# A change to a kernel

A Trainium2 kernel in raw Bass. Each change is traced through the code before it is run; then its result is given, and at the end why.

## The inputs

From the reference program:

~~~python
D_MODEL = 1024
BATCH = 1
SEQ = 256
DEPTH = 1
SSD_EXPAND = 2
SSD_D_INNER = SSD_EXPAND * D_MODEL
SSD_HEAD_DIM = 64
SSD_HEADS = SSD_D_INNER // SSD_HEAD_DIM
SSD_GROUPS = 4
SSD_HEADS_PER_GROUP = SSD_HEADS // SSD_GROUPS
SSD_STATE = 128
SSD_CONV = 4
SSD_CHUNK = 128
SSD_CONV_CH = SSD_D_INNER + 2 * SSD_GROUPS * SSD_STATE
SSD_DT_MIN = 0.001
SSD_DT_MAX = 0.1
DA_HEAD_DIM = 64
DA_HEADS = D_MODEL // (2 * DA_HEAD_DIM)
DA_V_DIM = 2 * DA_HEAD_DIM
DA_WIDTH = DA_HEADS * 2 * DA_HEAD_DIM
Q_BLOCK = 128
N_BRANCH = 2
D_FF = 2816
EPS = 1e-6
IN_SIZES = [SSD_D_INNER, SSD_CONV_CH, SSD_HEADS, DA_WIDTH, DA_WIDTH, DA_WIDTH, N_BRANCH * D_MODEL]
D_IN_PROJ = sum(IN_SIZES)
IN_SPLITS = np.cumsum(IN_SIZES)[:-1].tolist()
ROPE_THETA = 10000.0
BLOCK = 128
HEAD_DIM = 64
SWA_HEADS = 8
SWA_KV_HEADS = 2
SWA_GROUP = SWA_HEADS // SWA_KV_HEADS
WINDOW = 128
MLA_HEADS = 8
MLA_NOPE_DIM = 64
MLA_ROPE_DIM = 32
MLA_V_DIM = 64
MLA_QK_DIM = MLA_NOPE_DIM + MLA_ROPE_DIM
def setup_inputs(seed=0):
    out = dict(first_inputs(seed))
    for name, value in second_inputs(seed + 1).items():
        if name != "x":
            out[name + "_2"] = value
    return out
def setup_inputs(seed=0):
    import zlib
    import numpy as np
    out = dict(_drawn_inputs(seed))
    spreads = {}
    factors = {'gate_b': 8.0,
     'ssd_conv_b': 3.617,
     'ffn2_post_g': 3.24,
     'mix_norm_g_2': 8.0,
     'swa_sinks_2': 61.656,
     'q_norm_g_2': 8.0,
     'kv_norm_g_2': 8.0,
     'ffn_norm_g_2': 5.275,
     'final_norm_g_2': 8.237}
    for name, (base, spread) in spreads.items():
        noise = np.random.default_rng([zlib.crc32(name.encode()), seed]).standard_normal(out[name].shape)
        drawn = base * np.exp(spread * noise) if base else spread * noise
        out[name] = __import__('jax').numpy.asarray(drawn.astype(out[name].dtype))
    for name, factor in factors.items():
        out[name] = (out[name] * factor).astype(out[name].dtype)
    return out
~~~

## The kernel

This version passes the check below. Parts that the changes do not touch are left out, as marked.

~~~python
import math
from contextlib import ExitStack
import numpy as np
import concourse.bass as bass
from concourse import mybir
ALU = mybir.AluOpType
ACT = mybir.ActivationFunctionType
AX = mybir.AxisListType
F32 = mybir.dt.float32
F32R = mybir.dt.float32r
BF16 = mybir.dt.bfloat16
P = 128
D = 1024
KD = D // P
NT = 2
# ... lines 16 to 19 left out
HIDE = -1e30
SSD_INNER, SSD_GROUPS, SSD_HEADS, SSD_P, SSD_N = 2048, 4, 32, 64, 128
HPG = SSD_HEADS // SSD_GROUPS
# ... lines 23 to 27 left out
SWA_HEADS, SWA_KV, HD = 8, 2, 64
MLA_HEADS, NOPE, ROPE, MLA_V = 8, 64, 32, 64
MLA_QK = NOPE + ROPE
Q_RANK, KV_RANK = 384, 256
# ... lines 32 to 64 left out
C_Q = C_DT + SSD_HEADS
# ... lines 66 to 76 left out
WIDTH = {U_XZ + 2: KD * SSD_HEADS}
# ... lines 78 to 102 left out
GC = {}
# ... lines 104 to 108 left out
ROW = dict(dt_bias=0, a_log=32, skip=64, sinks=96)
N_ROWS = ROW["sinks"] + SWA_HEADS
def tables():
    r, c = np.arange(P)[:, None], np.arange(P)[None, :]
    hide = lambda keep: np.where(keep, 0.0, HIDE)
    causal = hide(r >= c)
    near = np.where(r >= c, r - c, -HIDE)
    cols = dict(
        ident=np.eye(P), upto=r <= c, after=r > c,
# ... lines 118 to 124 stand in the diff
        ang = (np.arange(TOK, dtype=np.float32)[:, None] * inv[None, :].astype(np.float32)).astype(np.float32)
        for f, fn in (("cos", np.cos), ("sin", np.sin)):
            t = fn(ang.astype(np.float64)).astype(np.float32)
            cols[f"{f}_{name}"] = t.reshape(NT, P, dim // 2).transpose(1, 0, 2).reshape(P, -1)
    at, n = {}, 0
    for k, v in cols.items():
        at[k] = (n, n + v.shape[1])
        n += v.shape[1]
    return np.concatenate([np.asarray(v, np.float32) for v in cols.values()], 1), at, n
TABLES, T_AT, N_TABLES = tables()
class Steps:
    def __init__(self, eng, sem):
        self.eng, self.sem, self.n = eng, sem, 0
    def inc(self, ins):
        self.n += 1
        ins.then_inc(self.sem, 1)
        return self.n
    def wait(self):
        self.eng.wait_ge(self.sem, self.n)
    def link(self, ins):
        self.inc(ins)
        self.wait()
def program(nc, w, out):
    with ExitStack() as ctx:
        def sb(name, shape, dt=F32):
            return ctx.enter_context(nc.sbuf_tensor(name, shape, dt))
        def sem(name):
            return ctx.enter_context(nc.semaphore(name))
        WL = sb("WL", [P, RING, UNIT], F32R)
        RAW = nc.alloc_sbuf_tensor_at("RAW", [P, RING, UNIT], F32, offset=nc.sbuf_base - 4 * RING * UNIT)
        WH = sb("WH", [P, RING, UNIT], F32R)
        H = sb("H", [P, NT, D])
        XN = sb("XN", [P, NT, D])
        XTH = sb("XTH", [P, KD, TOK], F32R)
        XTL = sb("XTL", [P, KD, TOK], F32R)
        KTH = sb("KTH", [P, 1024], F32R)
        KTL = sb("KTL", [P, 1024], F32R)
        SCAN = nc.alloc_sbuf_tensor_at("SCAN", [P, 2048], F32, offset=nc.sbuf_base - 2 * 4 * 1024)
        BUF1 = sb("BUF1", [P, NT, 2048])
        BUF2 = sb("BUF2", [P, NT, 2048])
        QK = sb("QK", [P, 8, 2, TOK])
        V = sb("V", [P, NT, D])
        GAIN = sb("GAIN", [P, 2048])
        SCR = sb("SCR", [P, 3072])
# ... lines 169 to 176 stand in the diff
        EX = sb("EX", [P, 2, NT, SSD_HEADS])
        SM = sb("SM", [P, 40])
        ACC = ctx.enter_context(nc.psum_tensor("ACC", [P, 4, 512], F32))
        PS = [ACC[:, i, :] for i in range(4)]
        PS += [ctx.enter_context(nc.psum_tensor(f"PS{i}", [P, 512], F32)) for i in range(4, 8)]
        def tab(name):
            return TAB[:, T_AT[name][0]:T_AT[name][1]]
        SUBLN = COLS[:, GC["subln"]:GC["subln"] + 1]
        IDENT, UPTO, AFTER = tab("ident"), tab("upto"), tab("after")
        BT = XN[:, 0, :].rearrange("p (g t) -> p g t", g=SSD_GROUPS)
# ... lines 187 to 194 stand in the diff
        HS = SCR[:, 512:1024].rearrange("p (t c) -> p t c", t=NT)
        TB = SCR[:, 1024:2048]
        MB = SCR[:, 0:2048].rearrange("p (b c) -> p b c", b=4)
        SMAP = SCR[:, 0:768].rearrange("p (m k) -> p m k", m=2)
        ATT = SCR[:, 768:1152]
        PT = SCR[:, 1152:1536]
        SQJ = SCR[:, 1536:1792]
        PROJ = BUF1[:].rearrange("p t c -> p (t c)")[:, 0:NT * PJ].rearrange("p (t c) -> p t c", t=NT)
        QM = SCR[:, 0:1536].rearrange("p (t h c) -> p t h c", t=NT, h=MLA_HEADS)
        KM = SCR[:, 1536:3072].rearrange("p (t h c) -> p t h c", t=NT, h=MLA_HEADS)
# ... lines 205 to 208 left out
        GPRE = SCR[:, 2048:3072]
# ... lines 210 to 212 left out
        raw = [sem(f"weights_loaded{i}") for i in range(RING)]
        w_hi, w_lo, w_used = sem("weights_hi"), sem("weights_lo"), sem("weights_used")
        x_loaded = [sem(f"x_loaded{t}") for t in range(NT)]
        loaded, tab_loaded, stored = sem("loaded"), sem("tables_loaded"), sem("stored")
        lam_loaded = sem("lam_loaded")
        gain_loaded, gpre_loaded, tile_half = map(sem, ("gain_loaded", "pre_gain_loaded", "first_tile_of_pair"))
        chunk_half = sem("chunk_half")
        act_steps, dve_steps, pool_steps = sem("act_steps"), sem("dve_steps"), sem("pool_steps")
        rstd_ok, xn_ok, xn_turned, xt_hi, xt_lo = map(sem, ("rstd_ok", "xn_ok", "xn_turned", "xt_hi", "xt_lo"))
        ident_loaded = sem("ident_loaded")
        swa_half = sem("swa_branch_half")
        gate0_kept = sem("gate0_kept")
        branch_half = sem("branch_half")
        h_turned = sem("hidden_turned")
        gate_ok, h_ready, hT_hi, hT_lo = map(sem, ("gate_ok", "hidden_ready", "hidden_hi", "hidden_lo"))
        y_sq, y_rs, h_done = map(sem, ("y_squares", "y_rstd", "h_done"))
# ... lines 229 to 239 stand in the diff
        lam_dot, lam_exp, lam_ok = map(sem, ("lam_dot", "lam_exp", "lam_ok"))
        scores, s_ready, p_exp, attn_ok, p_turned, p_kept, pv, o_kept, o_sq, o_rs, o_ok = map(
            sem, ("scores", "scores_masked", "probs", "attn_ok", "probs_turned", "probs_kept", "pv", "o_kept",
                  "o_squares", "o_rstd", "o_ok"))
        g_logit, gates_ok, merged, acc_read = map(sem, ("gate_logits", "gates_ok", "merged", "acc_read"))
        proj_kept, lat_rs, lat_ok, lat_turned, lat_hi, lat_lo, q_kept, kv_kept = map(
            sem, ("proj_kept", "lat_rstd", "lat_ok", "lat_turned", "lat_hi", "lat_lo", "q_kept", "kv_kept"))
        swa_roped, kdup_ok, swa_turned, swa_kept, mla_roped, kcat_ok, g2_kept, mla_turned, mla_kept = map(
            sem, ("swa_roped", "kdup_ok", "swa_turned", "swa_kept", "mla_roped", "kcat_ok", "gate2_kept",
                  "mla_turned", "mla_kept"))
        sc2, s2_ready, p2_exp, p2_turned, p2_kept, pv2, o2_kept, gates2 = map(
            sem, ("scores2", "scores2_masked", "probs2", "probs2_turned", "probs2_kept", "pv2", "o2_kept", "gates2"))
# ... lines 252 to 270 left out
        def _(sp):
            def load(c, src, wide, at=0, total=None):
                s = slot(c)
                rows = src.shape[0] // P
# ... lines 275 to 277 left out
                sp.dma_start(RAW[:, s, 0:rows * total].rearrange("p (k c) -> p k c", c=total)[:, :, at:at + wide],
# ... lines 279 to 287 left out
            def ffn_loads(u0, gate, up, down):
                for n, (kind, j) in enumerate(FF):
                    if kind == "d":
                        load(u0 + n, down[j * 256:(j + 1) * 256, :], D)
                    else:
                        gate_up(u0 + n, "ab".index(kind), j, gate, up)
                    if u0 == U_FFN1 and n == 0:
                        sp.dma_start(H[:, 1, :], x_in[:, 1, :]).then_inc(x_loaded[1], 16)
                    if u0 == U_FFN1 and n == 1:
                        sp.dma_start(TAB[:, P:], w["tables"][:, P:]).then_inc(tab_loaded, 16)
                        sp.dma_start(COLS[:], w["cols"]).then_inc(loaded, 16)
                        sp.dma_start(ROWS[:], w["rows"].partition_broadcast(P)).then_inc(loaded, 16)
# ... lines 300 to 310 left out
            sp.dma_start(IDENT, w["tables"][:, 0:P]).then_inc(ident_loaded, 16)
# ... lines 312 to 342 left out
        def _(act):
            own = Steps(act, act_steps)
            splits = iter(range(U_END))
            def split_hi():
# ... lines 347 to 351 left out
                nc.scalar.activation(WH[:, s, 0:n], RAW[:, s, 0:n], ACT.Copy).then_inc(w_hi, 1)
            def rsqrt(dst, src, n, signal, eps_scale=1.0 / D):
                own.wait()
                own.link(nc.scalar.activation(dst, src, ACT.Ln, scale=eps_scale, bias=EPS))
                nc.scalar.activation(dst, dst, ACT.Exp, scale=-0.5).then_inc(signal, 1)
# ... lines 357 to 359 left out
            def h_rstd(n, t):
# ... lines 361 to 367 left out
                nc.scalar.activation(RS[:, t:t + 1], RS[:, t:t + 1], ACT.Exp, scale=-0.5).then_inc(rstd_ok, 1)
            def xn_hi(n, t):
                for q in range(2):
                    act.wait_ge(xn_turned, 4 * n + 2 * t + q + 1)
                    nc.scalar.activation(XTH[:, 4 * q:4 * q + 4, t * P:(t + 1) * P],
                                         PS[6 + q][:].rearrange("p (k c) -> p k c", k=4), ACT.Copy).then_inc(xt_hi, 1)
            def chunk_tile(a, b, t):
                act.wait_ge(w_used, b + 1) if t else act.wait_ge(chunk_half, CHUNK[a] + 1)
            def ffn(f, u0):
                n0 = FF_STEPS * f
                def hidden_hi(j):
                    act.wait_ge(h_turned, n0 + j + 1)
                    nc.scalar.activation(KTH[:, half_of(j)], PS[6][:], ACT.Copy).then_inc(hT_hi, 1)
# ... lines 381 to 398 left out
            def y_rstd(m, unit, t, half):
# ... lines 400 to 405 left out
                nc.scalar.activation(RS[:, 8 + t:9 + t], RS[:, 8 + t:9 + t], ACT.Exp, scale=-0.5,
                                     bias=math.log(0.5) if half else 0.0).then_inc(y_rs, 1)
# ... lines 408 to 424 left out
            def kt_hi(n, prev_unit, scale=1.0):
                act.wait_ge(k_turned, n + 1)
                act.wait_ge(w_used, prev_unit)
                nc.scalar.activation(KTH[:, half_of(n)], PS[7][:], ACT.Copy, scale=scale).then_inc(k_hi, 1)
            def products(n0, u0, n, scale=1.0, turned=False):
                for j in range(n):
                    if j or not turned:
                        if j == 2:
                            act.wait_ge(tile_half, HALF[u0])
                        kt_hi(n0 + j, u0 + j - 1, scale)
# ... lines 435 to 449 left out
            def z_silu(n, a, b):
                for t in range(NT):
                    chunk_tile(a, b, t)
                    nc.scalar.activation(BUF2[:, t, n * 512:(n + 1) * 512], PS[4 + t][:], ACT.Silu).then_inc(z_kept, 1)
            for m, (kind, n, h) in enumerate(XZ):
                c = U_XZ + m
                if kind == "x":
                    act.wait_ge(w_used, c + 1)
                    if n:
                        act.wait_ge(conv_silu, n)
                    for f in range(2):
                        j = 2 * n + f
                        tap = GC["conv_w"] + 3 * XBC_TILES + j
                        ins = nc.scalar.activation(CONV[:, f * TOK:(f + 1) * TOK],
                                                   PS[n % 2][:, f * TOK:(f + 1) * TOK], ACT.Identity,
                                                   scale=COLS[:, tap:tap + 1],
                                                   bias=COLS[:, GC["conv_b"] + j:GC["conv_b"] + j + 1])
# ... lines 467 to 469 left out
                    if n < 8:
                        if n:
                            act.wait_ge(x_turned, n)
                        nc.scalar.activation(XSIL, CONV, ACT.Silu).then_inc(conv_silu, 1)
                    else:
                        nc.scalar.activation(BC[:, (n - 8) * 512:(n - 7) * 512], CONV, ACT.Silu).then_inc(conv_silu, 1)
                elif kind == "z":
# ... lines 477 to 482 stand in the diff
                    act.wait_ge(dt_abs, 1)
                    own.wait()
                    nc.scalar.activation(DT[:, 1, :], DT[:, 1, :], ACT.Exp).then_inc(dt_exp, 1)
                    act.wait_ge(lam_dot, 1)
                    nc.scalar.activation(SM[:, 36:38], SM[:, 36:38], ACT.Exp).then_inc(lam_exp, 1)
# ... lines 488 to 494 stand in the diff
                split_hi()
                if n == 13:
                    for t in range(NT):
                        chunk_tile(U_GATE0, U_GATE0 + 1, t)
                        nc.scalar.activation(BUF1[:, t, 0:512], PS[gate_bank(0, t)][:], ACT.Copy).then_inc(gate0_kept, 1)
                elif n == 12:
                    pass
                elif n < 8:
                    act.wait_ge(w_used, u + 1)
                    nc.scalar.activation(QK[:, 2 * (n % 4):2 * (n % 4) + 2, n // 4, :],
                                         PS[5 - n % 2][:].rearrange("p (f t) -> p f t", f=2),
                                         ACT.Copy).then_inc(qkv_kept, 1)
                elif n % 2:
                    for t in range(NT):
                        chunk_tile(u - 1, u, t)
                        nc.scalar.activation(V[:, t, (n - 9) * 256:(n - 7) * 256], PS[v_bank(n // 2 - 4, t)][:],
                                             ACT.Copy).then_inc(qkv_kept, 1)
            qkv(U_QKV)
            u = U_QKV + 1
# ... lines 514 to 528 stand in the diff
                        act.wait_ge(ssd_st, n + 1)
                        nc.scalar.activation(STATE, PS[6][:], ACT.Copy).then_inc(state_ok, 1)
                    act.wait_ge(y_gated, n + 1)
                    act.wait_ge(ssd_m, min(r + 1, 8)) if r < 8 else None
                    own.inc(nc.scalar.activation(T1, Y, ACT.Square, accum_out=SS[:, 4:5]))
                    rsqrt(RS[:, 4:5], SS[:, 4:5], n + 1, y_rms, 1.0 / GW)
                for _u in range(beside(r)):
                    qkv(u)
                    u += 1
            kt_hi(0, 0)
            for h in range(9):
                if h:
                    act.wait_ge(p_turned, h)
                    nc.scalar.activation(PT, PS[6][:, 0:384], ACT.Copy).then_inc(p_kept, 1)
                if h < 8:
# ... lines 544 to 547 left out
                    for m in range(2):
                        for i, ks in enumerate((slice(0, P), slice(P, 3 * P))):
                            n = 2 * i + m
                            ins = nc.scalar.activation(SMAP[:, m, ks], SMAP[:, m, ks], ACT.Exp, scale=0.125,
                                                       bias=SM[:, 4 + n:5 + n], accum_out=SM[:, 8 + n:9 + n])
                            if i == 0:
                                own.inc(ins)
                        ins.then_inc(p_exp, 1)
                if h:
                    act.wait_ge(o_kept, h)
                    for i in range(NT):
                        own.wait()
                        own.inc(nc.scalar.activation(SQJ[:, i * P:(i + 1) * P], XN[:, i, (h - 1) * P:h * P], ACT.Square,
# ... lines 561 to 579 left out
            for q in range(6):
                split_hi()
                if q % 2:
                    for t in range(NT):
                        chunk_tile(U_IN2 + q - 1, U_IN2 + q, t)
                        nc.scalar.activation(PROJ[:, t, q // 2 * IN2_W:(q // 2 + 1) * IN2_W],
                                             PS[in2_bank(q // 2, t)][:, 0:IN2_W], ACT.Copy).then_inc(proj_kept, 1)
                if q == 3:
                    own.wait()
                    act.wait_ge(proj_kept, 4)
                    for t in range(NT):
                        own.inc(nc.scalar.activation(XN[:, t, 0:Q_RANK], PROJ[:, t, LAT0:LAT0 + Q_RANK], ACT.Square,
                                                     scale=Q_RANK ** -0.5, accum_out=SS[:, t:t + 1]))
                        own.inc(nc.scalar.activation(XN[:, t, Q_RANK:Q_RANK + KV_RANK],
                                                     PROJ[:, t, LAT0 + Q_RANK:KR0], ACT.Square,
                                                     scale=KV_RANK ** -0.5, accum_out=SS[:, 2 + t:3 + t]))
                    rsqrt(RS[:, 0:4], SS[:, 0:4], 1, lat_rs, 1.0)
            def g2(n):
                split_hi()
                if n % 2:
                    for t in range(NT):
                        chunk_tile(g2_unit(n - 1), g2_unit(n), t)
                        nc.scalar.activation(BUF2[:, t, n // 2 * 512:(n // 2 + 1) * 512], PS[t][:],
                                             ACT.Copy).then_inc(g2_kept, 1)
            for j in range(3):
                act.wait_ge(lat_turned, 1 + j // 2)
                ins = nc.scalar.activation(KTH[:, j * TOK:(j + 1) * TOK],
                                           PS[6 + j // 2][:, (j % 2) * TOK:(j % 2 + 1) * TOK], ACT.Copy,
                                           scale=COLS[:, GC["q_lat"] + j:GC["q_lat"] + j + 1])
# ... lines 609 to 611 left out
            def swa_keep(r):
                act.wait_ge(swa_turned, r + 1)
                dst = GAIN[:, r * 512:(r + 1) * 512]
                nc.scalar.activation(dst, PS[(6, 4, 6)[r]][:], ACT.Copy).then_inc(swa_kept, 1)
# ... lines 616 to 623 left out
            for j in range(2):
                ins = nc.scalar.activation(KTH[:, j * TOK:(j + 1) * TOK], PS[7][:, j * TOK:(j + 1) * TOK], ACT.Copy,
                                           scale=COLS[:, GC["kv_lat"] + j:GC["kv_lat"] + j + 1])
# ... lines 627 to 633 left out
            for b in range(4):
                nc.scalar.activation(V[:, b // 2, (b % 2) * 512:(b % 2 + 1) * 512], PS[2 + b][:],
                                     ACT.Copy).then_inc(kv_kept, 1)
            for r in range(9):
                if r == 8:
                    kt_hi(16, U_OSWA - 1)
                if r < 8:
                    act.wait_ge(mla_turned, r + 1)
                    nc.scalar.activation(QK[0:MLA_QK, r, :, :], PS[7][0:MLA_QK, :].rearrange("p (a t) -> p a t", a=2),
                                         ACT.Copy).then_inc(mla_kept, 1)
                if r:
                    for a in range(2):
                        act.wait_ge(p2_turned, 2 * (r - 1) + a + 1)
                        nc.scalar.activation(PT2[a], PS[4 + a][:, 0:384], ACT.Copy).then_inc(p2_kept, 1)
                if r < 6:
                    g2(2 + r)
                if r < 8:
                    for a in range(2):
                        act.wait_ge(s2_ready, 2 * r + a + 1)
                        scale = (HD ** -0.5, MLA_QK ** -0.5)[a]
                        for i in range(NT):
                            p = SC[a][:, i * P:i * P + P * (i + 1)]
                            ins = nc.scalar.activation(p, p, ACT.Exp, scale=scale, bias=SM[:, 2 * a + i:2 * a + i + 1],
                                                       accum_out=SM[:, 4 + 2 * a + i:5 + 2 * a + i])
                            if a == 0 or i == 0:
                                own.inc(ins)
                        if a == 0:
                            ins = nc.scalar.activation(SM[:, 8:10], SM[:, 0:2], ACT.Exp,
                                                       bias=ROWS[:, ROW["sinks"] + r:ROW["sinks"] + r + 1])
# ... lines 663 to 683 left out
        def _(pool):
            def gain(name, n=1):
                pool.dma_start(GAIN[:, 0:n * D], w[name].partition_broadcast(P)).then_inc(gain_loaded, 16)
            def pre_gain(name):
                pool.dma_start(GPRE, w[name].partition_broadcast(P)).then_inc(gpre_loaded, 16)
            pre_gain("ffn1_pre_g")
            gain("ffn1_post_g")
            pool.wait_ge(xn_ok, 4)
            pre_gain("mix_pre_g")
            pool.wait_ge(h_done, NT)
# ... lines 694 to 712 stand in the diff
                nc.gpsimd.tensor_tensor(Y.rearrange("p (h c) -> p h c", h=HPG),
                                        BUF1[:, c, g * GW:(g + 1) * GW].rearrange("p (h c) -> p h c", h=HPG),
                                        skip.unsqueeze(2).to_broadcast([P, HPG, SSD_P]), ALU.mult).then_inc(skip_ok, 1)
            pool.wait_ge(ys_ok, 8)
            gain("gate_b", 2)
            pre_gain("ffn2_pre_g")
            pool.wait_ge(g_logit, 8)
# ... lines 720 to 725 left out
            for t in range(NT):
                ins = nc.gpsimd.tensor_copy(
                    KDUP[:, t], PROJ[:, t, KA0:VA0].rearrange("p (j c) -> p j c", j=SWA_KV).unsqueeze(2)
                    .to_broadcast([P, SWA_KV, 2, HD]))
# ... lines 730 to 735 left out
        def _(dve):
            own = Steps(dve, dve_steps)
            tt, ts, stt = nc.vector.tensor_tensor, nc.vector.tensor_scalar, nc.vector.scalar_tensor_tensor
            splits = iter(range(U_END))
            def split_lo():
# ... lines 741 to 745 left out
                tt(WL[:, s, 0:n], RAW[:, s, 0:n], WH[:, s, 0:n].bitcast(F32), ALU.subtract).then_inc(w_lo, 1)
            def xn(n, t):
                dve.wait_ge(rstd_ok, NT * n + t + 1)
                dve.wait_ge(gpre_loaded, 16 * (n + 1))
                for q in range(2):
                    a = slice(q * 512, (q + 1) * 512)
                    stt(XN[:, t, a], H[:, t, a], RS[:, t:t + 1], GPRE[:, a], ALU.mult, ALU.mult).then_inc(xn_ok, 1)
            def xn_lo(n, t):
                for q in range(2):
                    dve.wait_ge(xt_hi, 4 * n + 2 * t + q + 1)
                    a = (slice(None), slice(4 * q, 4 * q + 4), slice(t * P, (t + 1) * P))
                    tt(XTL[a], PS[6 + q][:].rearrange("p (k c) -> p k c", k=4), XTH[a].bitcast(F32),
                       ALU.subtract).then_inc(xt_lo, 1)
            def ffn(f, u0):
                n0 = FF_STEPS * f
                def hidden_lo(j):
                    dve.wait_ge(hT_hi, n0 + j + 1)
                    tt(KTL[:, half_of(j)], PS[6][:], KTH[:, half_of(j)].bitcast(F32), ALU.subtract).then_inc(hT_lo, 1)
                for j in range(FF_STEPS):
# ... lines 765 to 769 left out
                    for t in range(NT):
                        dve.wait_ge(gate_ok, 2 * (n0 + j) + t + 1)
                        tt(HS[:, t, :], PS[4 + t][:, 256:512], SG[:, t, :], ALU.mult).then_inc(h_ready, 1)
# ... lines 773 to 780 left out
            def y_gain(m, unit, t):
# ... lines 782 to 784 left out
                own.inc(tt(TB,
                           ACC[:, 2 * t:2 * t + 2, :].rearrange("p b c -> p (b c)"), GAIN[:, 0:D], ALU.mult))
            def residual(m, t):
                dve.wait_ge(y_rs, NT * post_no[m] + t + 1)
                own.wait()
                stt(H[:, t, :], TB, RS[:, 8 + t:9 + t], H[:, t, :],
                    ALU.mult, ALU.add).then_inc(h_done, 1)
            def add_h(m, unit, t):
                dve.wait_ge(tile_half, HALF[unit - 1]) if t == 0 else dve.wait_ge(w_used, unit + 1)
                for h in range(2):
                    s = H[:, t, h * 512:(h + 1) * 512]
                    ins = tt(s, PS[2 * t + h][:], s, ALU.add)
                    ins.then_inc(h_done, 1) if h else own.inc(ins)
# ... lines 798 to 818 left out
            def kt_lo(n, scale=None):
                dve.wait_ge(k_hi, n + 1)
                if scale is None:
                    ins = tt(KTL[:, half_of(n)], PS[7][:], KTH[:, half_of(n)].bitcast(F32), ALU.subtract)
                else:
                    ins = stt(KTL[:, half_of(n)], PS[7][:], scale, KTH[:, half_of(n)].bitcast(F32), ALU.mult, ALU.subtract)
# ... lines 825 to 827 left out
            def products(n0, u0, n, scale=None, turned=False):
                for j in range(n):
                    if j or not turned:
                        kt_lo(n0 + j, scale)
# ... lines 832 to 838 left out
            xn(0, 0)
            xn_lo(0, 0)
            split_lo()
            xn(0, 1)
            split_lo()
            xn_lo(0, 1)
            split_lo()
# ... lines 846 to 853 stand in the diff
            def x_keep(m):
                dve.wait_ge(x_turned, m + 1)
                nc.vector.tensor_copy(
                    BUF1[:, :, m * 256:(m + 1) * 256].rearrange("p t (f c) -> p f t c", f=2),
                    PS[6 + m % 2][:].rearrange("p (f t c) -> p f t c", f=2, t=NT)).then_inc(x_kept, 1)
            def step_sizes(c):
                dve.wait_ge(w_used, U_XZ + 3)
                bias = ROWS[:, ROW["dt_bias"]:ROW["dt_bias"] + 32].unsqueeze(1).to_broadcast([P, NT, 32])
                tt(DT[:, 0, :].rearrange("p (t h) -> p t h", t=NT),
                   PS[2][:].rearrange("p (t c) -> p t c", t=NT)[:, :, 0:32], bias, ALU.add).then_inc(dt_raw, 1)
                dve.wait_ge(dt_raw, 1)
                stt(DT[:, 1, :], DT[:, 0, :], -1.0, DT[:, 0, :], ALU.mult, ALU.min).then_inc(dt_abs, 1)
                own.link(ts(DT[:, 0, :], DT[:, 0, :], 0.0, None, ALU.max))
                dve.wait_ge(lam_loaded, 16)
                lam = XDT[:, 0:256].rearrange("p (a b c) -> p a b c", a=2, b=2)
                T1L = T1[:, 0:128].rearrange("p (a c) -> p a c", a=2)
                own.link(tt(T1L, lam[:, :, 0, :], lam[:, :, 1, :], ALU.mult))
                nc.vector.tensor_reduce(SM[:, 36:38], T1L, AX.X, ALU.add).then_inc(lam_dot, 1)
                split_lo()
                dve.wait_ge(dt_exp, 1)
                e, y, z, q = DT[:, 1, :], DT[:, 2, :], DT[:, 3, :], DT[:, 4, :]
                own.link(ts(y, e, 2.0, None, ALU.add))
                own.link(nc.vector.reciprocal(y, y))
                own.link(tt(y, y, e, ALU.mult))
                own.link(tt(z, y, y, ALU.mult))
                own.link(ts(q, z, 1.0 / 15, None, ALU.mult))
                for d in (13, 11, 9, 7, 5, 3):
                    own.link(stt(q, q, 1.0 / d, z, ALU.add, ALU.mult))
                own.link(stt(q, q, 1.0, y, ALU.add, ALU.mult))
                own.link(stt(DT[:, 2, :], q, 2.0, DT[:, 0, :], ALU.mult, ALU.add))
                stt(DT[:, 3, :].rearrange("p (t h) -> p t h", t=NT), DT[:, 2, :].rearrange("p (t h) -> p t h", t=NT), -1.0,
                    DT[:, 5, 0:32].unsqueeze(1).to_broadcast([P, NT, 32]), ALU.mult, ALU.mult).then_inc(a_ok, 1)
                dve.wait_ge(lam_exp, 1)
                own.link(tt(SM[:, 38:39], SM[:, 37:38], SM[:, 36:37], ALU.subtract))
                ts(SM[:, 39:40], SM[:, 38:39], -LAM_INIT, None, ALU.add).then_inc(lam_ok, 1)
                dve.wait_ge(lam_ok, 1)
                own.link(ts(ROWS[:, ROW["dt_bias"]:ROW["dt_bias"] + 8], ROWS[:, ROW["sinks"]:ROW["sinks"] + 8], -1.0, None, ALU.mult))
            for m, (kind, n, h) in enumerate(XZ):
                c = U_XZ + m
                if kind == "dt":
                    step_sizes(c)
                    continue
                if kind == "x":
                    dve.wait_ge(conv_1, n + 1)
                    for back in (1, 2, 3):
                        for f in range(2):
                            j = GC["conv_w"] + (CONV_K - 1 - back) * XBC_TILES + 2 * n + f
                            dst = CONV[:, f * TOK + back:(f + 1) * TOK]
                            ins = stt(dst, PS[n % 2][:, f * TOK:(f + 1) * TOK - back], COLS[:, j:j + 1], dst,
# ... lines 903 to 905 left out
                            else:
                                own.inc(ins)
                        if back < 3:
                            own.wait()
                    if 1 <= n <= 8:
                        x_keep(n - 1)
                split_lo()
# ... lines 913 to 920 stand in the diff
                return ap.rearrange("p (h c) -> p h c", h=HPG)
            def heads_bc(ap):
                return ap.unsqueeze(2).to_broadcast([P, HPG, SSD_P])
            split_lo()
            for r in range(9):
                if r < 8:
                    g, c = divmod(r, 2)
                    xs = BUF1[:, c, g * GW:(g + 1) * GW]
                    hs = slice(c * 32 + g * HPG, c * 32 + (g + 1) * HPG)
                    if r:
                        dve.wait_ge(ssd_y, r)
                    own.link(tt(by_head(XDT), by_head(xs), heads_bc(DT[:, 2, hs]), ALU.mult))
                    if c == 0:
                        tt(by_head(XDEC), by_head(XDT), heads_bc(EX[:, 1, c, g * HPG:(g + 1) * HPG]),
                           ALU.mult).then_inc(xdec_ok, 1)
                if r:
# ... lines 937 to 939 left out
                    dve.wait_ge(ssd_y, r)
                    own.link(tt(Y, PS[3][:], Y, ALU.add))
                    if c:
                        dve.wait_ge(ssd_st, r)
                        own.link(tt(by_head(T1), by_head(PS[6][:]),
                                    heads_bc(EX[:, 0, c, g * HPG:(g + 1) * HPG]), ALU.mult))
                        own.link(tt(Y, Y, T1, ALU.add))
# ... lines 947 to 958 stand in the diff
                else:
                    def g0(n):
                        return n // 2
                for _u in range(beside(r)):
                    split_lo()
            kt_lo(0)
            slopes = [2.0 ** (-8.0 * (h + 1) / DA_HEADS) for h in range(DA_HEADS)]
# ... lines 966 to 970 left out
            for h in range(9):
                if h < 8:
# ... lines 973 to 978 left out
                    for m in range(2):
                        own.inc(stt(SMAP[:, m, :], tab("dist"), f, PS[4 + m][:, 0:384], ALU.mult, ALU.add))
                    own.wait()
                    own.inc(nc.vector.tensor_reduce(SM[:, 0:2], SMAP[:, :, 0:P], AX.X, ALU.max))
                    own.link(nc.vector.tensor_reduce(SM[:, 2:4], SMAP[:, :, P:3 * P], AX.X, ALU.max))
                    ts(SM[:, 4:8], SM[:, 0:4], -0.125, None, ALU.mult).then_inc(s_ready, 1)
# ... lines 985 to 988 left out
                if h < 8:
                    dve.wait_ge(p_exp, 2 * (h + 1))
                    own.link(nc.vector.reciprocal(SM[:, 12:16], SM[:, 8:12]))
                    own.link(ts(SM[:, 16:20], SM[:, 12:16], SM[:, 39:40], None, ALU.mult))
                    if h:
                        dve.wait_ge(p_turned, h)
                    own.inc(ts(ATT[:, 0:P], SMAP[:, 0, 0:P], SM[:, 12:13], None, ALU.mult))
                    own.link(ts(ATT[:, P:3 * P], SMAP[:, 0, P:3 * P], SM[:, 14:15], None, ALU.mult))
                    own.inc(stt(ATT[:, 0:P], SMAP[:, 1, 0:P], SM[:, 17:18], ATT[:, 0:P], ALU.mult, ALU.add))
                    stt(ATT[:, P:3 * P], SMAP[:, 1, P:3 * P], SM[:, 19:20], ATT[:, P:3 * P], ALU.mult,
# ... lines 999 to 1003 left out
            tt(o4, o4, RS[:].unsqueeze(2).to_broadcast([P, 16, P]), ALU.mult).then_inc(o_ok, 1)
            dve.wait_ge(gain_loaded, 48)
            def first_merge(gates, b, signal):
                t, cols = b // 2, slice((b % 2) * 512, (b % 2 + 1) * 512)
                tt(V[:, t, cols], PS[b][:], gates[:, t, cols], ALU.mult).then_inc(signal, 1)
            def second_merge(m, gates, unit):
                def product(b):
                    g = slice(D + (b % 2) * 512, D + (b % 2) * 512 + 512)
                    own.inc(tt(MB[:, b, :], PS[b][:], gates[:, b // 2, g], ALU.mult))
                def add(b):
                    v = V[:, b // 2, (b % 2) * 512:(b % 2 + 1) * 512]
                    tt(v, v, MB[:, b, :], ALU.add).then_inc(merged, 1)
# ... lines 1016 to 1054 left out
            def rope(x, cos, sin, heads, half, signal):
# ... lines 1056 to 1067 left out
                tt(x2, x2, t[2], ALU.add).then_inc(signal, 1)
# ... lines 1069 to 1110 left out
            for r in range(9):
                if r == 8:
                    kt_lo(16)
                if r < 8:
                    for a in range(2):
# ... lines 1116 to 1130 left out
                        else:
                            ts(SM[:, 2:4], SM[:, 22:24], -MLA_QK ** -0.5, None, ALU.mult).then_inc(s2_ready, 1)
# ... lines 1133 to 1164 left out
            for t in range(NT):
                dve.wait_ge(rstd_ok, NT * 5 + t + 1)
                stt(XN[:, t, :], H[:, t, :], RS[:, t:t + 1], GAIN[:, 0:D], ALU.mult, ALU.mult).then_inc(out_ok, 1)
        @block.tensor
        def _(pe):
            mm = nc.tensor.matmul
# ... lines 1171 to 1256 left out
            def rows(c, first, last, banks=0, half=0, by_tile=None, tile_free=None):
# ... lines 1258 to 1307 left out
            def turn_tile(n, src, k0, t):
                pe.wait_ge(k_lo, n)
                for k in range(4):
                    ins = nc.tensor.transpose(PS[7][:, k * P:(k + 1) * P], src[:, t, (k0 + k) * P:(k0 + k + 1) * P],
                                              IDENT)
                ins.then_inc(k_turned, 1)
            def pair_rows(u, i, t, half, first, last):
# ... lines 1315 to 1325 left out
                elif i:
# ... lines 1327 to 1340 left out
            def turn_rows(n, src, k0):
                if n:
                    pe.wait_ge(k_lo, n)
                for k in range(2):
                    for t in range(NT):
                        ins = nc.tensor.transpose(PS[7][:, k * TOK + t * P:k * TOK + (t + 1) * P],
                                                  src[:, t, (k0 + k) * P:(k0 + k + 1) * P], IDENT)
# ... lines 1348 to 1352 left out
            def turn_x(n):
                pe.wait_ge(conv_silu, n + 1)
                if n >= 2:
                    pe.wait_ge(x_kept, n - 1)
                for f in range(2):
                    for t in range(NT):
                        ins = nc.tensor.transpose(PS[6 + n % 2][:, f * TOK + t * P:f * TOK + (t + 1) * P],
                                                  XSIL[:, f * TOK + t * P:f * TOK + (t + 1) * P], IDENT)
                ins.then_inc(x_turned, 1)
            for m, (kind, n, h) in enumerate(XZ):
                c = U_XZ + m
                if kind == "x":
# ... lines 1365 to 1369 left out
                elif kind == "dt":
                    narrow(c, 2, SSD_HEADS)
                elif n and h:
                    second_half(c, (4, 5))
                elif n:
                    first_half(c, (4, 5), lambda t: pe.wait_ge(z_kept, 2 * n - 1 + t))
                if (kind, n, h) == ("z", 1, 1):
# ... lines 1377 to 1385 stand in the diff
                    for g in range(SSD_GROUPS):
                        ins = nc.tensor.transpose(PS[6][:, g * P:(g + 1) * P], BT[:, g, 0:P], IDENT)
                    ins.then_inc(x_turned, 1)
            def qkv(u):
                n = u - U_QKV
                if n < 8:
                    pe.wait_ge(z_kept, 8) if n < 2 else pe.wait_ge(qkv_kept, n - 1)
                    channels(u, 5 - n % 2)
                elif n % 2 == 0:
                    v = n // 2 - 4
                    first_half(u, (v_bank(v, 0), v_bank(v, 1)), lambda t: pe.wait_ge(qkv_kept, ((7, 8), (8, 9))[v][t]))
# ... lines 1397 to 1403 stand in the diff
            for r in range(9):
# ... lines 1405 to 1427 stand in the diff
                    else:
                        pe.wait_ge(state_ok, n // 2 + 1)
# ... lines 1430 to 1436 stand in the diff
                    if u < U_GATE0:
                        qkv(u)
                    elif u == U_GATE0:
                        first_half(u, (4, 7), lambda t: pe.wait_ge(qkv_kept, 10 + t))
                    else:
                        second_half(u, (4, 7))
                    u += 1
            pe.wait_ge(gate0_kept, 2)
            pe.wait_ge(qkv_kept, 12)
            turn_rows(0, BUF2, 0)
            for h in range(9):
                if h:
# ... lines 1449 to 1451 left out
                    for b in range(3):
                        ins = nc.tensor.transpose(PS[6][:, b * P:(b + 1) * P], ATT[:, b * P:(b + 1) * P], IDENT)
                    ins.then_inc(p_turned, 1)
                if h < 8:
                    if h:
                        pe.wait_ge(s_ready, h)
                    for m in range(2):
                        ms = slice(m * 64, (m + 1) * 64)
                        mm(PS[4 + m][:, 0:P], QK[ms, h, 0, 0:P], QK[ms, h, 1, 0:P], start=True, stop=True)
                        ins = mm(PS[4 + m][:, P:3 * P], QK[ms, h, 0, P:TOK], QK[ms, h, 1, :], start=True, stop=True)
                    ins.then_inc(scores, 1)
                if h:
                    pe.wait_ge(p_kept, h)
                    vs = slice((h - 1) * P, h * P)
                    mm(PS[6][:, 0:P], PT[:, 0:P], V[:, 0, vs], start=True, stop=True)
                    mm(PS[6][:, P:2 * P], PT[:, P:2 * P], V[:, 0, vs], start=True, stop=False)
                    mm(PS[6][:, P:2 * P], PT[:, 2 * P:3 * P], V[:, 1, vs], start=False, stop=True).then_inc(pv, 1)
                if h < 8:
# ... lines 1470 to 1476 left out
                    rows(U_SSDW + h, h == 0, h == 7, half=h % 2)
            for n in range(1, 4):
                if n == 1:
                    pe.wait_ge(s_ready, 8)
                elif n == 2:
# ... lines 1482 to 1549 left out
            for r in range(9):
# ... lines 1551 to 1567 left out
                def score(a, qt, kt, r):
# ... lines 1569 to 1571 left out
                    mm(PS[2 + a][:, P:3 * P], qt[:, P:TOK], kt[:, :], start=True, stop=True).then_inc(sc2, 1)
# ... lines 1573 to 1620 left out
def kernel(**inputs):
# ... lines 1622 to 1628 left out
    rows = [v[k][0] for k in ("ssd_dt_bias", "ssd_A_log", "ssd_D", "swa_sinks_2")]
# ... lines 1630 to 1644 left out
~~~

## The check

Each version is built for the chip and then run in the instruction-level simulator with its race detector on. The run must end, and the outputs must be finite and agree with the reference within bounds. A version can fail by a data race, a semaphore race, a deadlock, NaN or inf, wrong values, a read of memory that it has not written, or a refusal by the build. The simulator fills memory that was never written with NaN and refuses most reads of bytes that still belong to an earlier tile. The race detector takes semaphore waits and drains, with what follows from them, as order. Queue order serves between TensorE's matmuls and transposes, except in the row-tile case below; on another engine it does not order a compute instruction's write after an earlier compute instruction's read, whatever the distance. It also counts as data races, when nothing orders them, two engines on one PSUM bank and 32-partition quadrant, reads included; two matmuls from different row tiles of one tiling mode into one bank and quadrant; and two Pool instructions in which different Q7 cores both read or both write the same 16 partitions, the cores being counted from each operand's start partition. A wait on an engine's compute instruction covers its earlier compute instructions. Most reads of SBUF or PSUM bytes last written under another tensor's name are refused, padding included.

## Change 1, to the kernel above

~~~diff
--- before.py
+++ after.py
@@ -118,7 +118,6 @@
         swa=np.concatenate([causal, hide(c > r), causal], 1),
         mla=np.concatenate([causal, np.zeros((P, P)), causal], 1),
         dist=np.concatenate([near, P + r - c, near], 1),
-        causal_t=hide(r <= c),
     )
     for name, dim in (("a", HD), ("b", ROPE)):
         inv = np.float32(10000.0) ** (-np.arange(0, dim, 2, dtype=np.float32) / np.float32(dim))
@@ -169,8 +168,9 @@
         COLS = sb("COLS", [P, N_COLS])
         ROWS = sb("ROWS", [P, N_ROWS])
         TAB = sb("TAB", [P, N_TABLES])
-        ID16 = sb("ID16", [P, P], BF16)
-        MASK16 = sb("MASK16", [P, 4, P], BF16)
+        CBM = sb("CBM", [P, P])
+        CUMT = sb("CUMT", [2 * SSD_HEADS, P])
+        cum_rows = nc.dram_tensor("cum_rows", (2 * SSD_HEADS, P), F32, kind="Internal").ap()
         SS = sb("SS", [P, 16])
         RS = sb("RS", [P, 16])
         DT = sb("DT", [P, 6, 64])
@@ -187,8 +187,8 @@
         CT = XN[:, 1, :].rearrange("p (g t) -> p g t", g=SSD_GROUPS)
         CONV = SCR[:, 0:512]
         XSIL = SCR[:, 512:1024]
-        E = SCR[:, 0:1024].rearrange("p (h l) -> p h l", h=HPG)
-        AB = SCR[:, 1024:2048].rearrange("p (h l) -> p h l", h=HPG)
+        DECAY = [SCR[:, 1024 * n:1024 * (n + 1)].rearrange("p (h l) -> p h l", h=HPG) for n in (1, 0)]
+        CUM = DT[:, 4, :]
         XDT, XDEC, STATE, Y = (SCAN[:, 512 * n:512 * n + 512] for n in range(4))
         T1, B0 = SCR[:, 2048:2560], SCR[:, 2560:3072]
         SG = SCR[:, 0:512].rearrange("p (t c) -> p t c", t=NT)
@@ -229,11 +229,13 @@
         out_ok = sem("out_ok")
         conv_1, conv_done, conv_silu, x_turned, x_kept = map(
             sem, ("conv_first_tap", "conv_done", "conv_silu", "x_turned", "x_kept"))
-        consts16, dt_raw, z_kept, qkv_kept = map(sem, ("consts16", "dt_raw", "z_kept", "qkv_kept"))
-        dt_abs, dt_exp, a_ok, cums, cums_exp, cums_neg = map(
-            sem, ("dt_abs", "dt_exp", "a_ok", "cums", "cums_exp", "cums_neg"))
-        ab_ok, ssd_mm, ssd_cb, ssd_e, ssd_m, xdec_ok, ssd_y, ssd_st = map(
-            sem, ("a_spread", "ssd_sums", "ssd_cb", "ssd_decay", "ssd_mix", "ssd_xdec", "ssd_y", "ssd_state"))
+        dt_raw, z_kept, qkv_kept = map(sem, ("dt_raw", "z_kept", "qkv_kept"))
+        cum_kept, cum_stored, cum_spread = sem("cum_rows_kept"), sem("cum_rows_stored"), [
+            sem(f"cum_rows_spread{n}") for n in range(2)]
+        dt_abs, dt_exp, a_ok, cums, cums_exp, cum_cols = map(
+            sem, ("dt_abs", "dt_exp", "a_ok", "cums", "cums_exp", "cum_columns"))
+        ssd_cb, ssd_cbm, ssd_e, ssd_m, xdec_ok, ssd_y, ssd_st = map(
+            sem, ("ssd_cb", "ssd_cb_masked", "ssd_decay", "ssd_mix", "ssd_xdec", "ssd_y", "ssd_state"))
         state_ok, skip_ok, y_read, y_gated, y_rms, ys_ok = map(
             sem, ("state_ok", "skip_ok", "y_read", "y_gated", "y_rms", "ys_ok"))
         k_turned, k_hi, k_lo = map(sem, ("k_turned", "k_hi", "k_lo"))
@@ -477,6 +479,9 @@
                     split_hi()
                     if n and h:
                         z_silu(n, c - 3, c)
+                    if (n, h) == (1, 1):
+                        act.wait_ge(cums, 1)
+                        nc.scalar.activation(CUMT[:], PS[3][0:2 * SSD_HEADS, P:2 * P], ACT.Copy).then_inc(cum_kept, 1)
                 else:
                     split_hi()
                     own.inc(nc.scalar.activation(DT[:, 5, 0:32], ROWS[:, ROW["a_log"]:ROW["a_log"] + 32], ACT.Exp))
@@ -488,7 +493,7 @@
                     nc.scalar.preload_act_table(ACT.Silu)
                     z_silu(0, U_XZ, U_XZ + 1)
             ln_exp()
-            act.wait_ge(cums_neg, 1)
+            act.wait_ge(cum_cols, 1)
             nc.scalar.activation(EX[:].rearrange("p a t h -> p (a t h)"), PS[3][:, 0:128], ACT.Exp).then_inc(cums_exp, 1)
             def qkv(u):
                 n = u - U_QKV
@@ -514,15 +519,13 @@
             for r in range(9):
                 if r < 8:
                     g, c = divmod(r, 2)
-                    act.wait_ge(ssd_mm, r + 1)
-                    if r:
-                        act.wait_ge(ssd_y, r)
-                    else:
-                        act.wait_ge(x_kept, 9)
+                    act.wait_ge(cum_spread[r % 2], 16 * (r // 2 + 1))
+                    E = DECAY[r % 2]
                     for e in range(HPG):
-                        ins = nc.scalar.activation(E[:, e, :], PS[e // 4][:, (e % 4) * P:(e % 4 + 1) * P], ACT.Exp,
-                                                   bias=DT[:, 4, c * 32 + g * HPG + e:c * 32 + g * HPG + e + 1])
-                    ins.then_inc(ssd_e, 1)
+                        ins = nc.scalar.activation(E[:, e, :], E[:, e, :], ACT.Relu, scale=-1.0,
+                                                   bias=CUM[:, c * 32 + g * HPG + e:c * 32 + g * HPG + e + 1])
+                    own.link(ins)
+                    nc.scalar.activation(E, E, ACT.Exp, scale=-1.0).then_inc(ssd_e, 1)
                 if r:
                     n = r - 1
                     if n % 2 == 0:
@@ -694,19 +697,25 @@
             gain("ssd_norm_g", 2)
             pool.dma_start(XDT[:, 0:256], w["lam"].partition_broadcast(P)).then_inc(lam_loaded, 16)
             pool.wait_ge(loaded, 32)
-            pool.wait_ge(a_ok, 1)
-            def spread_a(r):
+            pool.wait_ge(cum_kept, 1)
+            pool.dma_start(cum_rows, CUMT[:]).then_inc(cum_stored, 16)
+            pool.wait_ge(cum_stored, 16)
+            def spread_cum(r):
                 g, c = divmod(r, 2)
-                if r:
-                    pool.wait_ge(ssd_mm, r)
-                a = DT[:, 3, c * 32 + g * HPG:c * 32 + (g + 1) * HPG]
-                nc.gpsimd.tensor_copy(AB, a.unsqueeze(2).to_broadcast([P, HPG, P])).then_inc(ab_ok, 1)
+                if r == 1:
+                    pool.wait_ge(conv_silu, 12)
+                    pool.wait_ge(x_turned, 9)
+                elif r:
+                    pool.wait_ge(ssd_y, r - 1)
+                rows = cum_rows[c * 32 + g * HPG:c * 32 + (g + 1) * HPG, :].rearrange("h l -> (h l)")
+                pool.dma_start(DECAY[r % 2].rearrange("p h l -> p (h l)"),
+                               rows.partition_broadcast(P)).then_inc(cum_spread[r % 2], 16)
             for r in range(8):
                 g, c = divmod(r, 2)
                 if r == 0:
-                    spread_a(0)
+                    spread_cum(0)
                 if r < 7:
-                    spread_a(r + 1)
+                    spread_cum(r + 1)
                 if r:
                     pool.wait_ge(ys_ok, r)
                 skip = ROWS[:, ROW["skip"] + g * HPG:ROW["skip"] + (g + 1) * HPG]
@@ -846,8 +855,6 @@
             dve.wait_ge(loaded, 32)
             dve.wait_ge(ident_loaded, 16)
             dve.wait_ge(tab_loaded, 16)
-            own.inc(nc.vector.tensor_copy(ID16[:], IDENT))
-            nc.vector.tensor_copy(MASK16[:], tab("causal_t").unsqueeze(1).to_broadcast([P, 4, P])).then_inc(consts16, 1)
             own.link(ts(SUBLN, SUBLN, 1.0 - LAM_INIT, None, ALU.mult))
             ffn(0, U_FFN1)
             boundary(0, U_FFN1 + len(FF) - 1, 1)
@@ -913,8 +920,7 @@
             dve.wait_ge(x_turned, 9)
             nc.vector.tensor_copy(B0, PS[6][:]).then_inc(x_kept, 1)
             dve.wait_ge(cums, 1)
-            ts(DT[:, 4, :].rearrange("p (t h) -> p t h", t=NT),
-               PS[3][:, 0:64].rearrange("p (t h) -> p t h", t=NT), -1.0, None, ALU.mult).then_inc(cums_neg, 1)
+            nc.vector.tensor_copy(CUM, PS[3][:, 0:64]).then_inc(cum_cols, 1)
             dve.wait_ge(cums_exp, 1)
             dve.wait_ge(gain_loaded, 32)
             def by_head(ap):
@@ -947,12 +953,12 @@
                     zs = BUF2[:, c, g * GW:(g + 1) * GW]
                     tt(Y, Y, zs, ALU.mult).then_inc(y_gated, 1)
                 if r < 8:
+                    dve.wait_ge(ssd_cb, r + 1)
+                    tt(CBM[:], PS[2][:, 0:P], UPTO, ALU.mult).then_inc(ssd_cbm, 1)
+                    dve.wait_ge(ssd_cbm, r + 1)
                     dve.wait_ge(ssd_e, r + 1)
-                    dve.wait_ge(ssd_cb, r + 1)
-                    for b in range(2):
-                        ins = tt(E[:, 4 * b:4 * b + 4, :], E[:, 4 * b:4 * b + 4, :],
-                                 PS[2][:, 0:P].unsqueeze(1).to_broadcast([P, 4, P]), ALU.mult)
-                    ins.then_inc(ssd_m, 1)
+                    E = DECAY[r % 2]
+                    tt(E, E, CBM[:].unsqueeze(1).to_broadcast([P, HPG, P]), ALU.mult).then_inc(ssd_m, 1)
                 if r:
                     dve.wait_ge(y_rms, r)
                     stt(zs, Y, RS[:, 4:5], GAIN[:, g0(n) * GW:(g0(n) + 1) * GW], ALU.mult, ALU.mult).then_inc(ys_ok, 1)
@@ -1377,9 +1383,9 @@
                     pe.wait_ge(a_ok, 1)
                     for k, tri in enumerate((UPTO, AFTER)):
                         for v in range(NT):
-                            ins = mm(PS[3][:, k * 64 + v * 32:k * 64 + (v + 1) * 32], tri, DT[:, 3, v * 32:(v + 1) * 32],
-                                     start=True, stop=True)
-                    ins.then_inc(cums, 1)
+                            mm(PS[3][:, k * 64 + v * 32:k * 64 + (v + 1) * 32], tri, DT[:, 3, v * 32:(v + 1) * 32],
+                               start=True, stop=True)
+                    mm(PS[3][0:2 * SSD_HEADS, P:2 * P], DT[:, 3, :], UPTO, start=True, stop=True).then_inc(cums, 1)
                 if (kind, n, h) == ("x", 11, 0):
                     pe.wait_ge(conv_silu, 10)
                     pe.wait_ge(x_kept, 7)
@@ -1397,7 +1403,6 @@
                 else:
                     second_half(u, (v_bank(n // 2 - 4, 0), v_bank(n // 2 - 4, 1)))
             qkv(U_QKV)
-            pe.wait_ge(consts16, 1)
             pe.wait_ge(conv_silu, 12)
             pe.wait_ge(z_kept, 8)
             u = U_QKV + 1
@@ -1405,23 +1410,16 @@
                 if r < 8:
                     g, c = divmod(r, 2)
                     if r:
-                        pe.wait_ge(ssd_e, r)
-                        pe.wait_ge(ssd_m, r)
+                        pe.wait_ge(ssd_cbm, r)
                     mm(PS[2][:, 0:P], BT[:, g, c * P:(c + 1) * P], CT[:, g, c * P:(c + 1) * P], start=True,
                        stop=True).then_inc(ssd_cb, 1)
-                    pe.wait_ge(ab_ok, r + 1)
-                    for b in range(2):
-                        mm(PS[b][:], ID16[:], MASK16[:].rearrange("p h l -> p (h l)"), start=True, stop=False)
-                        for e in range(4):
-                            ins = mm(PS[b][:, e * P:(e + 1) * P], AB[:, 4 * b + e, :], UPTO, start=False, stop=e == 3)
-                    ins.then_inc(ssd_mm, 1)
                 if r:
                     n = r - 1
                     g, c = divmod(n, 2)
                     if n:
                         pe.wait_ge(y_gated, n)
                     pe.wait_ge(cums_exp, 1)
-                    pe.wait_ge(cums_neg, 1)
+                    pe.wait_ge(cum_cols, 1)
                     if c == 0:
                         pe.wait_ge(xdec_ok, n // 2 + 1)
                         mm(PS[6][:], B0[:, g * P:(g + 1) * P], XDEC, start=True, stop=True).then_inc(ssd_st, 1)
@@ -1430,7 +1428,7 @@
                         mm(PS[6][:], CT[:, g, P:TOK], STATE, start=True, stop=True).then_inc(ssd_st, 1)
                     pe.wait_ge(ssd_m, r)
                     for e in range(HPG):
-                        ins = mm(PS[3][:, e * SSD_P:(e + 1) * SSD_P], E[:, e, :], XDT[:, e * SSD_P:(e + 1) * SSD_P],
+                        ins = mm(PS[3][:, e * SSD_P:(e + 1) * SSD_P], DECAY[n % 2][:, e, :], XDT[:, e * SSD_P:(e + 1) * SSD_P],
                                  start=True, stop=True)
                     ins.then_inc(ssd_y, 1)
                 for _u in range(beside(r)):
~~~

### Trace

1. The diff in order.
   - The table `causal_t` goes.
   - `ID16` and `MASK16` go; `CBM` [128,128], `CUMT` [64,128] and DRAM `cum_rows` [64,128] come.
   - `E`/`AB` become `DECAY[0]` = SCR[1024:2048] and `DECAY[1]` = SCR[0:1024]; `CUM` is `DT[:, 4, :]`.
   - Semaphores: `consts16`, `ab_ok`, `ssd_mm` and `cums_neg` go; `cum_kept`, `cum_stored`, `cum_spread[2]`, `cum_cols` and `ssd_cbm` come.
   - ACT: a copy PS[3][0:64,128:256] -> CUMT at ("z",1,1); Relu then Exp in place in `DECAY`.
   - Pool: store, then eight broadcast loads.
   - DVE: `CUM` copy, `CBM` product, one wide `E` product.
   - PE: one more matmul into PS[3]; sums in PS[0] and PS[1] go, with waits on `ssd_e`, `ab_ok` and `consts16`.

2. Arithmetic. `upto=r <= c`. The old columns are sum over k<=m of a[k,h], with h the free index. The new `mm(..., DT[:, 3, :], UPTO)` gives out[h,l] = sum over k<=l of a[k,h], which is the same quantity as rows. Relu with scale -1 and bias CUM gives max(0, cum[m]-cum[l]). Since `a` is negative (factor -1.0 times step times exp), this equals cum[m]-cum[l] for m<=l. Exp with scale -1 gives exp(cum[l]-cum[m]). For m>l Relu gives a nonnegative number, so Exp stays at most 1, and `CBM` holds zero there through UPTO. The old mask meant the same. The row index c*32+g*8 matches the layout v*32+h. No overflow, and values agree.

3. Does the extra matmul disturb PS[3]? All five are start and stop, so a later `first_mm` clears only bits, not data, as the Trainium skill's PSUM page says. Columns 0:128 and 128:256 are disjoint. Operands are F32 in SBUF with K=128; the output is 64 partitions from 0. `cums` now rides on the last matmul, so it covers all five.

4. Do ACT and DVE meet on bank 3? ACT reads partitions 0:64 after `act.wait_ge(cums, 1)`; DVE reads PS[3][:,0:64] after `cums` too, which alone would be a bank conflict. DVE first passes `dve.wait_ge(x_turned, 9)`. The ninth increment is the B0 transpose at ("x",11,0), which waits `conv_silu` 10. `z_silu(n, c - 3, c)` puts two units between z halves, and twelve x units must fit, so ("z",1,1) precedes x unit 9 on ACT. Therefore `conv_silu` 10 covers the CUMT copy, and x_turned 9 orders DVE after it. ACT's EX read waits `cum_cols`. PE writes PS[3] again only after `cums_exp` and `cum_cols`. Clean.

5. Does ACT's new wait close a cycle? PE at ("z",1,1) needs `a_ok`, which DVE gives inside `step_sizes` at the dt unit, with ACT's `dt_exp` issued at the same unit. ACT has already issued its split for the unit. No cycle.

6. DRAM trip. Pool waits `cum_kept` 1, stores, waits `cum_stored` 16, then loads: the full count means landed data. All 64 rows are written. Each load is 1024 contiguous floats broadcast to 128 partitions, with the same F32 type on both sides.

7. `DECAY[0]`, r=0, has no wait of its own. SCR[1024:2048] was `TB` in the first FFN; Pool passed `h_done` NT, and `cum_kept` follows DVE's `a_ok`. Closed. `DECAY[1]`, r=1, covers CONV and XSIL: `conv_silu` 12 covers ACT's last reads and, through the convolution it consumes, DVE's work; `x_turned` 9 covers the eight XSIL transposes on PE.

8. Reuse. r=2 waits `ssd_y` 1, meaning n=0 has read DECAY[0]. r=5 waits 4, meaning n=3 has read DECAY[1]. r=7 waits 6, meaning n=5 has. ACT's and DVE's accesses come before those through `ssd_m`. ACT waits 16*(r//2+1): r=0 gives 16, r=2 gives 32 and r=7 gives 64 on the other semaphore. The second load of a semaphore is issued after `ssd_y`, hence after ACT met the first count, so no two loads share a count.

9. Pool's skip product reads BUF1. The old path came through `ssd_mm`. Now at r=0 Pool has called `spread_cum(1)`, so it holds `conv_silu` 12. DVE issues x_keep(7) in unit n=8, before its taps for n=9 to 11, and ACT's twelfth Silu consumes those taps. The exact wait is in left-out lines 467 to 469, but the same conv data flow needs it. Y is guarded by `ys_ok`.

10. ACT loses `x_kept` 9 and `ssd_y` r. CUM is ordered by `cum_cols`. Eight Relus touch separate slices; `own.link(ins)` waits on the last, which covers the earlier ones before Exp. T1 and RS writes still wait `y_gated`, behind DVE's previous `ys_ok`. STATE is rewritten after the next `ssd_st`. Relu is in every table set, so the Exp set stays.

11. CBM. Each DVE read follows `dve.wait_ge(ssd_cbm, r + 1)`. The overwrite at r+1 follows DVE's `ssd_y` r+1, which PE raised after `ssd_m` r+1: the write-after-read is ordered. PS[2] is rewritten after `ssd_cbm` r. Its first write follows `a_ok`, behind the dt read.

12. PE's removed waits. PS[6]'s first product waits `cum_cols`, behind the B0 copy on DVE. XDT and DECAY reads wait `ssd_m` r. PS[0] and PS[1] have no readers now; earlier conv readers are behind `conv_silu` 12. UPTO is behind `a_ok`, after DVE's `tab_loaded`.

13. Cycle check at r=1 and r=4. Pool's load for r+1 needs `ssd_y` r; PE gives it after `ssd_m` r, whose load was issued in Pool's trip r-2 (trip 0 for r=1). It also needs `y_gated` r-1, which needs Pool's skip of trip r-2. At r=4 these are the load for 3 and the skip for 2, both issued in trip 2. The last load, r=7, leaves in trip 6. Progress holds.

14. Space shrinks: 256+1024+512 bytes go, 512+512 come. CUMT is written and read on 64 partitions only.

15. Forecast: no fault survives. The riskiest access is DVE's read of PS[3] beside ACT's CUMT read, closed by `dve.wait_ge(x_turned, 9)` through `pe.wait_ge(conv_silu, 10)`. What risk remains sits in unprinted lines.

Verdict before the run: it passes the check (chance of passing: 88 in 100).

### Result

The version passed the check. It also gave the right result on a Trainium2 chip.

## Why change 1 passed

A near version produced NaN or inf:

~~~text
NonfiniteError: dt.float32@SCR_set+1152:[[3072, 128], [1, 128]]_acted has 971 nonfinite elements, 5.926513671875%
~~~

From that version to this one (the hunks that bear on the fault; 3 others are left out):

~~~diff
--- before.py
+++ after.py
@@ -189,4 +189,5 @@
         XSIL = SCR[:, 512:1024]
         DECAY = [SCR[:, 1024 * n:1024 * (n + 1)].rearrange("p (h l) -> p h l", h=HPG) for n in (1, 0)]
+        CUM = DT[:, 4, :]
         XDT, XDEC, STATE, Y = (SCAN[:, 512 * n:512 * n + 512] for n in range(4))
         T1, B0 = SCR[:, 2048:2560], SCR[:, 2560:3072]
@@ -522,7 +523,8 @@
                     E = DECAY[r % 2]
                     for e in range(HPG):
-                        ins = nc.scalar.activation(E[:, e, :], E[:, e, :], ACT.Exp,
-                                                   bias=DT[:, 4, c * 32 + g * HPG + e:c * 32 + g * HPG + e + 1])
-                    ins.then_inc(ssd_e, 1)
+                        ins = nc.scalar.activation(E[:, e, :], E[:, e, :], ACT.Relu, scale=-1.0,
+                                                   bias=CUM[:, c * 32 + g * HPG + e:c * 32 + g * HPG + e + 1])
+                    own.link(ins)
+                    nc.scalar.activation(E, E, ACT.Exp, scale=-1.0).then_inc(ssd_e, 1)
                 if r:
                     n = r - 1
@@ -919,6 +921,5 @@
             nc.vector.tensor_copy(B0, PS[6][:]).then_inc(x_kept, 1)
             dve.wait_ge(cums, 1)
-            ts(DT[:, 4, :].rearrange("p (t h) -> p t h", t=NT),
-               PS[3][:, 0:64].rearrange("p (t h) -> p t h", t=NT), -1.0, None, ALU.mult).then_inc(cums_neg, 1)
+            nc.vector.tensor_copy(CUM, PS[3][:, 0:64]).then_inc(cum_cols, 1)
             dve.wait_ge(cums_exp, 1)
             dve.wait_ge(gain_loaded, 32)
@@ -958,5 +959,5 @@
                     dve.wait_ge(ssd_e, r + 1)
                     E = DECAY[r % 2]
-                    stt(E, E, 1.0, CBM[:].unsqueeze(1).to_broadcast([P, HPG, P]), ALU.min, ALU.mult).then_inc(ssd_m, 1)
+                    tt(E, E, CBM[:].unsqueeze(1).to_broadcast([P, HPG, P]), ALU.mult).then_inc(ssd_m, 1)
                 if r:
                     dve.wait_ge(y_rms, r)
~~~

The easiest place to break was the exponential over the whole square, masked entries included. Partition m and column l need exp(cum[l]-cum[m]) only where m<=l. There the exponent is at most zero, since `cum` sums negative steps. Where m>l the difference is positive and can be large.

The passing version evaluates `ACT.Relu, scale=-1.0` with bias `CUM`, giving max(0, cum[m]-cum[l]), then `ACT.Exp, scale=-1.0`. Every result is at most 1. `CBM`, already multiplied by `UPTO`, zeroes m>l.

The near version applied `ACT.Exp` directly with bias -cum[m] and clamped only afterwards, with `ALU.min` on DVE. Its message names `SCR_set+1152`, 128 columns wide, just activated. `DECAY[0]` starts at 1024, so this is its head slice 1. There 971 of 16384 elements, 5.9265 %, were nonfinite, which overflow of positive exponents explains. The clamp and mask came one instruction too late for a check on finite values along the way. The rule comes from the check and the message. What the near version's final outputs would be is not run.

The deleted `causal_t` mask had added `HIDE` before the exponential, which protected the original in the same way.

The trace in hindsight. The forecast was right. Step 2 decided it: Relu bounds the exponent, so "Exp stays at most 1". Step 15 ranked the bank-3 reads as riskiest; the near run shows the numeric range was a real danger, which step 2 had already closed.

Step 12 says "PS[0] and PS[1] have no readers now". That is false as written: `g2` copies `PS[t]` for t 0 and 1, and `first_merge` reads `PS[b]`. Only the decay sums' readers disappeared.

Step 4 guessed the order of `XZ` ("twelve x units must fit"), which is left out. Steps 7 and 9 rest partly on the left-out waits between DVE's taps and ACT's Silu. The pass settles these in the simulator, and the deadlock doubt of steps 5 and 13. The chip run shows a right result, not each ordering.

To carry over. When an additive mask before an exponential becomes a multiplicative mask after it, check the exponent's sign and size in the masked half too, because a later clamp or zero does not stop inf at the exponential's own output.
